# A change to a kernel

A Trainium2 kernel in raw Bass. Each change is traced through the code before it is run; then its result is given, and at the end why.

## The inputs

From the reference program:

~~~python
D_MODEL = 1024
BATCH = 1
SEQ = 512
DEPTH = 1
N_MIXERS = 3
NORM_EPS = 1e-6
RW_HEAD = 64
RW_HEADS = D_MODEL // RW_HEAD
RW_WIDTH = RW_HEADS * RW_HEAD
RW_DECAY_RANK = 64
RW_AAA_RANK = 64
RW_VRES_RANK = 32
RW_GN_EPS = 64e-5
SSD_EXPAND = 2
SSD_WIDTH = SSD_EXPAND * D_MODEL
SSD_HEAD = 64
SSD_HEADS = SSD_WIDTH // SSD_HEAD
SSD_GROUPS = 8
SSD_STATE = 128
SSD_CONV = 4
SSD_CHUNK = 128
SSD_CONV_DIM = SSD_WIDTH + 2 * SSD_GROUPS * SSD_STATE
SB_HEAD = 64
SB_HEADS = D_MODEL // SB_HEAD
SB_WIDTH = SB_HEADS * SB_HEAD
SB_BLOCK = 128
SB_SCALE = 1.0 / math.sqrt(SB_HEAD)
CTX_LEN = 256
GRID_W = 64
F_WIDTH = D_MODEL // 2
F_GROUPS = 4
F_GROUP_DIM = F_WIDTH // F_GROUPS
HEAD_DIM = 64
NA_WIDTH = D_MODEL - F_WIDTH
NA_HEADS = NA_WIDTH // HEAD_DIM
MIX_WIDTH = F_WIDTH + NA_WIDTH
IN_COLS = 2 * F_WIDTH + 4 * NA_WIDTH
WIN_ROWS_MAX = 8
WIN_COLS = 16
EPS = 1e-6
NEG_INF = -1e30
_drawn_inputs = setup_inputs
def setup_inputs(seed=0):
    out = dict(first_inputs(seed))
    for name, value in second_inputs(seed + 1).items():
        if name != "x":
            out[name + "_2"] = value
    return out
def setup_inputs(seed=0):
    import zlib
    import numpy as np
    out = dict(_drawn_inputs(seed))
    spreads = {}
    factors = {'l0_w_up': 5.234,
     'l0_k_k': 3.035,
     'l0_gn_b': 8.0,
     'norm_g_2': 7.303,
     'b_ada_2': 3.648,
     'q_norm_g_2': 8.0,
     'k_norm_g_2': 8.0,
     'rel_bias_2': 46.808}
    for name, (base, spread) in spreads.items():
        noise = np.random.default_rng([zlib.crc32(name.encode()), seed]).standard_normal(out[name].shape)
        drawn = base * np.exp(spread * noise) if base else spread * noise
        out[name] = __import__('jax').numpy.asarray(drawn.astype(out[name].dtype))
    for name, factor in factors.items():
        out[name] = (out[name] * factor).astype(out[name].dtype)
    return out
~~~

## The kernel

This version passes the check below. Parts that the changes do not touch are left out, as marked.

~~~python
import math
from contextlib import ExitStack
import numpy as np
import concourse.bass as bass
from concourse import mybir
T, D, P = 512, 1024, 128
KT, NT = D // P, T // P
PAIRS, HEADS, HD = 8, 16, 64
BLK = 16
LEVELS = 2
CH, NE = 64, T // 64
BATCHES, UNITS = 4, 16
# ... lines 13 to 16 left out
CTX, NAH, GW, GH = 256, 8, 64, 8
# ... lines 18 to 21 left out
RB = 15 * 31
RBW = 7 * 31 + 32
RBPAD = 8
# ... lines 25 to 38 left out
def shape_constants():
    f = np.float32
    i, j = np.arange(P)[:, None], np.arange(P)[None, :]
    s, t = i % CH, j[:, 0:CH]
    strict, incl = (s < t).astype(f), (s <= t).astype(f)
    c = np.zeros((P, CONST_W), f)
    def put(name, a):
        at, w = CONST[name]
        c[:, at:at + w] = a
    put("ident", np.eye(P, dtype=f))
    put("heads", (i // HD == j // HD).astype(f))
    put("gram", np.concatenate([strict, incl], 1))
    levels = []
    for l in range(LEVELS):
        b = BLK << l
        even = np.concatenate([np.arange(a, a + b) for a in range(0, CH, 2 * b)])
        levels.append((s // b == even[None, :] // b + 1).astype(f))
    put("level", np.concatenate(levels, 1))
    put("ones", 1.0)
    put("blocks", (s // BLK == t // BLK).astype(f))
    put("reset", np.broadcast_to(np.arange(T) % CH > 0, (P, T)).astype(f))
    cl, key = np.arange(P)[:, None] // GH, np.arange(WIN)[None, :] // GH
    near = []
    for tile in (0, 1, 3):
        q, k = 16 * tile + cl, 16 * tile - 8 + key
        first = np.clip(q - 8, 0, GW - 16)
        near.append(np.where((k >= first) & (k < first + 16), 0.0, -1e30).astype(f))
# ... lines 66 to 75 stand in the diff
    MUL, ADD, SUB, MAX = ALU.mult, ALU.add, ALU.subtract, ALU.max
    stack = ExitStack()
# ... lines 78 to 84 stand in the diff
        class Room:
            def __init__(self, at, end):
                self.at, self.end = at, end
            def take(self, width, parts=P):
                at = self.at
                self.at += width
                assert self.at <= self.end, (self.at, self.end)
                return arena[0:parts, at:at + width]
# ... lines 93 to 103 left out
        def con(name):
            at, w = CONST[name]
            return CON[:, at:at + w]
# ... lines 107 to 113 left out
        def small(w):
            at = sm.at
            sm.at += w
            assert sm.at <= SMALL_W
            return SMALL[:, at:at + w]
# ... lines 119 to 126 left out
        MODS = small(48).rearrange("p (c k) -> p c k", k=2)
        GSC = small(16).rearrange("p (c k) -> p c k", k=2)
        CST = small(8)
        MXN = small(32)
        SUMS = small(80)
# ... lines 132 to 137 stand in the diff
        KB = roomA.take(4096).rearrange("p (c t) -> p c t", c=KT)
        ab_at = roomA.at
        AB = roomA.take(4096).rearrange("p (c t) -> p c t", c=KT)
        v_at = roomA.at
        V_ = roomA.take(4096)
        V = V_.rearrange("p (t n) -> p t n", t=NT)
        VC = V_.rearrange("p (e n) -> p e n", e=NE)
        ht_at = roomA.at
        HT_ = roomA.take(KT * 513)
        HT = HT_.rearrange("p (c t) -> p c t", c=KT)
        b0 = roomA.at
        DX = roomA.take(4096).rearrange("p (c t) -> p c t", c=KT)
        XI = [roomA.take(4096).rearrange("p (c t) -> p c t", c=KT) for _ in range(2)]
        GT = XI[1]
        as_mix = lambda at: arena[:, at:at + 4096].rearrange("p (c t) -> p c t", c=KT)
        MIXES = [AB, as_mix(v_at), XI[1], as_mix(v_at), XI[0], DX]
        XHI, XLO = [{m: [rounded(f"{n}{m}_{c}", at + c * T, T) for c in range(KT)] for m, at in places}
# ... lines 155 to 160 left out
        side = [slice(HD * i, HD * i + HD) for i in range(2)]
        SIGW, CSUM, E2, KMOD = [roomA.take(512) for _ in range(4)]
        SQ2 = [roomA.take(512) for _ in range(2)]
        root_b = roomA.take(520)
        ROOT = [roomA.take(512), root_b[:, 0:512]]
        E1 = root_b.rearrange("p (e t) -> p e t", e=NE)
# ... lines 167 to 174 stand in the diff
        GM = [arena[:, at:at + 1024].rearrange("p (h c n) -> p h c n", h=2, c=4)
              for at in (b0, b0 + 1024, b0 + 2048, b0 + 3072)]
        XS = arena[:, ht_at:ht_at + 1536].rearrange("p (g s c n) -> p g s c n", g=3, s=2, c=4)
# ... lines 178 to 186 left out
        YT = [yt3[:, 1024 * i:1024 * i + 1024] for i in range(3)] + [arena[:, xi0 + 2048:xi0 + 3072]]
        YG = [y.rearrange("p (c t) -> p c t", c=KT) for y in YT]
# ... lines 189 to 194 left out
        XNP = dlo.take(KT * PADT).rearrange("p (c t) -> p c t", c=KT)
        MIX = XNP[:, :, 0:T]
# ... lines 197 to 203 stand in the diff
        WX = arena[:, xr_at + 4096:xr_at + 6144].rearrange("p (k n) -> p k n", k=KT)
        QT = dlo.take(2048).rearrange("p (c t) -> p c t", c=4)
        CK = dlo.take(1024).rearrange("p (c t) -> p c t", c=4)
        KTP = dlo.take(4 * PADT).rearrange("p (c t) -> p c t", c=4)
        GX = dlo.take(1024)
        gate_flat = HT_[:, 0:4096]
        GATE = gate_flat.rearrange("p (c t) -> p c t", c=8)
        CX = gate_flat[:, 0:2048].rearrange("p (t n) -> p t n", t=2)
        CNT = gate_flat[:, 2048:4096].rearrange("p (c t) -> p c t", c=KT)
        CNJ = gate_flat[:, 2048:3072]
        X1 = arena[:, b0:b0 + 4096].rearrange("p (t n) -> p t n", t=NT)
        dhi = Room(b0 + 4096, END)
        VP = dhi.take(7 * 512).rearrange("p (t n) -> p t n", t=7)
# ... lines 217 to 224 stand in the diff
        W2LO = [rounded(f"w_out2_lo{i}", wr_at + 2048 * i, 2048) for i in range(3)]
        pr = dhi.at
        w2hi = [rounded(f"w_out2_hi{i}", at, 2048) for i, at in enumerate((pr, pr + 2048, b0 + 4096))]
# ... lines 228 to 232 left out
        DROOT = [GX[:, 0:512], dlo.take(512)]
        datt = Room(pr, END)
        PB = [datt.take(512) for _ in range(4)]
# ... lines 236 to 241 stand in the diff
        consts_here, ups_here, x_again, ctx_here, rel_here, wx_here = [
            sem(n) for n in ("consts_here", "ups_here", "x_again", "ctx_here", "rel_here", "wx_here")]
        x_here = [sem(f"x_here{t}") for t in range(NT)]
        out_stored = [sem(f"out_stored{i}") for i in range(4)]
        act_steps, dve_steps, pool_steps = sem("act_steps"), sem("dve_steps"), sem("pool_steps")
        act_phase, dve_phase, pool_phase = sem("act_phase"), sem("dve_phase"), sem("pool_phase")
        x_squared, x_scaled, mixed = sem("x_squared"), sem("x_scaled"), sem("mixed")
        k_scaled, k_squared, kk_done = sem("k_scaled"), sem("k_squared"), sem("kk_done")
        csum_ready, decays_ready, a_ready, kmod_ready, rk_ready, kappa_ready, bonus_done = [
            sem(n) for n in ("csum_ready", "decays_ready", "a_ready", "kmod_ready", "rk_ready", "kappa_ready",
                             "bonus_done")]
        xn_rounded, xn_split, weights_split_d = sem("xn_rounded"), sem("xn_split"), sem("weights_split_d")
        mx_rounded, mx_split, mx_split_d, w2_rounded, w2_split = [
            sem(n) for n in ("mx_rounded", "mx_split", "mx_split_d", "w2_rounded", "w2_split")]
        weights_rounded, weights_split, mix_rough, mix_rounded = [
            sem(n) for n in ("weights_rounded", "weights_split", "mix_rough", "mix_rounded")]
        vectors_ready, gate_tanh, c_tanh = [sem(n) for n in ("vectors_ready", "gate_tanh", "c_tanh")]
        y_zeroed, ab_ready, inverted, expanded = [sem(n) for n in ("y_zeroed", "ab_ready", "inverted", "expanded")]
        lt_back, inv_out = sem("lt_back"), sem("inv_out")
        lt_out = [sem(f"lt_out{i}") for i in range(2)]
        inv_back = [sem(f"inv_back{b}") for b in range(2)]
        mods_block, pv_done, sums_inverted = sem("mods_block"), sem("pv_done"), sem("sums_inverted")
        sums_spread = sem("sums_spread")
        mods_copied = sem("mods_copied")
        z_ready, y_ready, x_grown, x_added = [[sem(f"{n}{l}") for l in range(LEVELS)] for n in
                                              ("z_ready", "y_ready", "x_grown", "x_added")]
        rhs_ready, values_made, rhs_copied, sa_ready, sa_copied, v_beside, y_made, s_made, s_updated, y_copied = [
            sem(n) for n in ("rhs_ready", "values_made", "rhs_copied", "sa_ready", "sa_copied", "v_beside", "y_made", "s_made",
                             "s_updated", "y_copied")]
        centred, gn_squared, gn_sums, gn_root, y_normed, bv_ready, y_gated = [
            sem(n) for n in ("centred", "gn_squared", "gn_sums", "gn_root", "y_normed", "bv_ready", "y_gated")]
# ... lines 273 to 279 stand in the diff
        for first in (D, 0):
            stream += [cols(w_in, first + P * b, P) for b in range(KT)]
        stream += [cols(w_in, 2 * D + 256 * b, 256) for b in range(4)]
        split_g = len(stream)
        stream += [cols(w_in, 3 * D + P * b, P) for b in range(KT)]
        stream += [cols(w_ada, 256 * b, 256) for b in range(12)]
        stream += [cols(w_out, 256 * b, 256) for b in range(3)]
# ... lines 287 to 293 stand in the diff
        def block_view(n):
            _, k, w = stream[n]
            return WR[n % 3][:, 0:k * w].rearrange("p (k n) -> p k n", k=k)
        class Steps:
            def __init__(self, eng, s):
                self.eng, self.s, self.n = eng, s, 0
            def did(self, ins):
                ins.then_inc(self.s, 1)
                self.n += 1
# ... lines 303 to 307 left out
        where, uses = {}, [0] * 8
        block_key = {}
        def arrived(eng, key):
            b, n = where[key]
            eng.wait_ge(bank_full[b], n)
            return banks[b]
        def free(ins, key):
            ins.then_inc(bank_free[where[key][0]], 1)
        def stored(eng, key):
            b, n = where[key]
            eng.wait_ge(bank_free[b], n)
# ... lines 319 to 330 left out
        BESIDE = [("g2", c) for c in (4, 5, 6, 7, 0, 1, 2, 3)] + [("f", c) for c in range(4)]
# ... lines 332 to 334 left out
        def ends(i):
            return ((i + 1) * 3 * KT - 1) // A_PAIR
# ... lines 337 to 343 stand in the diff
        @block.tensor
        def _(pe):
            mm = nc.tensor.matmul
            taken = [0]
            def weights():
                n = taken[0]
                taken[0] += 1
                pe.wait_ge(weights_here[n % 3], 16 * (n // 3 + 1))
                return block_view(n)
# ... lines 353 to 359 left out
            def next_bank(key, n=6):
                turn[0] = (turn[0] + 1) % n
                return out_bank(key, turn[0])
            def full(ins, key):
                ins.then_inc(bank_full[where[key][0]], 1)
                block_key[taken[0] - 1] = key
            def split_weights():
                if taken[0] in SPLIT_A:
                    pe.wait_ge(weights_split, SPLIT_A.index(taken[0]) + 1)
                else:
                    pe.wait_ge(weights_split_d, SPLIT_D.index(taken[0]) + 1)
                weights()
                i = (taken[0] - 1) % 3
                return WLO[i], WHI[i]
            def split_product(o, w_lo, w_hi, x_lo, x_hi, k):
                wk = slice(k * P, (k + 1) * P)
                mm(o[:, :], w_hi[:, wk], x_hi, start=(k == 0), stop=False)
                mm(o[:, :], w_hi[:, wk], x_lo, start=False, stop=False)
                return mm(o[:, :], w_lo[:, wk], x_hi, start=False, stop=(k == KT - 1))
            def accumulate(o, lhs, rhs, n=KT):
                for k in range(n):
                    last = mm(o, lhs(k), rhs(k), start=(k == 0), stop=(k == n - 1))
                return last
# ... lines 383 to 397 left out
            for m, name in ((2, "k"), (3, "r")):
                for c in range(KT):
# ... lines 400 to 406 left out
                    if m == 3:
                        pe.wait_ge(k_squared, c + 1)
                        o = next_bank(("kss", c))
                        ins = mm(o[:, :], heads1, SQ2[c % 2], start=True, stop=True)
# ... lines 411 to 425 left out
            def first_l(c):
                pe.wait_ge(ab_ready, c + 1)
                o = [next_bank(("lt", c, h)) for h in range(2)]
                for j in range(NT):
                    at = slice(j * P, (j + 1) * P)
                    for h in range(2):
                        last = mm(o[h][:, at], AB[side[h], c, at], AR[side[h], 0, c, at], start=True, stop=True,
                                  skip_group_check=True)
                        if j == NT - 1:
                            last.then_inc(bank_full[where["lt", c, h][0]], 1)
            for c in range(KT):
                o = [next_bank((name, c)) for name in ("w", "a")]
# ... lines 438 to 466 stand in the diff
            others_done(pe, 1, None)
            def gram(g):
# ... lines 469 to 471 left out
                for i in range(4):
                    c = 4 * hb + i
                    for s in range(2):
                        for h in range(2):
                            src = (AB, KB)[s]
# ... lines 477 to 480 left out
            def turned(g):
# ... lines 482 to 484 left out
                for i in range(4):
                    for s in range(2):
                        for h in range(2):
                            src = (AB, KB)[s]
# ... lines 489 to 788 left out
            for p in range(PU + 2):
# ... lines 790 to 796 left out
                if p < PU:
# ... lines 798 to 822 stand in the diff
                for k in range(4):
                    stored(pe, ("yf", k))
                full(accumulate(o[:, :], lambda k: w[:, k, n * P:(n + 1) * P], lambda k: YF[:, k, :], 4), ("fo", n))
            for h in range(2):
# ... lines 827 to 829 left out
                full_ins.then_inc(bank_full[where["gx", h][0]], 1)
# ... lines 831 to 885 left out
        def _(act):
# ... lines 887 to 903 left out
            def round_weights(i):
                n = (SPLIT_A + SPLIT_D)[i]
                act.wait_ge(weights_here[n % 3], 16 * (n // 3 + 1))
                A(WHI[n % 3][:, :], WR[n % 3][:, 0:1024], ACT.Copy).then_inc(weights_rounded, 1)
            def round_mix(m, c):
                act.wait_ge(mix_rough, KT * nth_split[m] + c + 1)
                A(XHI[m][c][:, :], MIXES[m][:, c, :], ACT.Copy).then_inc(mix_rounded, 1)
# ... lines 911 to 937 left out
            def copy_l(c):
                for h in range(2):
# ... lines 940 to 945 left out
                    dst = bass.AP(lt_dram.tensor, at * NT * P * (P + 1), [[P, P], [P * (P + 1), NT], [1, P]])
                    act.dma_start(dst, LTS[h].rearrange("p (j t) -> p j t", j=NT)).then_inc(lt_out[h], 16)
# ... lines 948 to 957 stand in the diff
                act.dma_start(dst, XO.rearrange("p q s a b -> p (q s) (a b)")).then_inc(inv_out, 16)
            def fetch_inverse(b):
                act.wait_ge(inv_out, 16 * (b + 1))
                for q in range(2):
                    for s in range(2):
                        for h in range(2):
                            first = (4 * b + 2 * q + s) * P * BLK * BLK + h * 2 * T * BLK
                            src = bass.AP(inv_dram.tensor, first, [[BLK, CH], [CH * BLK, 2 * NE], [1, BLK]])
                            dst = XST[side[h], b, s, q * 2:q * 2 + 2].rearrange("p c e n -> p (c e) n")
                            act.dma_start(dst, src).then_inc(inv_back[b], 16)
            for c in range(KT):
# ... lines 969 to 977 left out
                A(E1[:, :, 1:CH + 1], csum, ACT.Exp, scale=-KAPPA)
# ... lines 979 to 1014 stand in the diff
                for h in range(2):
                    o = arrived(act, ("turn", g, h))
                    free(A(BK[:, g % 3, h], o[:, 0:256].rearrange("p (c n) -> p c n", c=4), ACT.Copy), ("turn", g, h))
            def copy_rhs(g):
                act.wait_ge(rhs_ready, g + 1)
                A(RH, rhs_out, ACT.Copy).then_inc(rhs_copied, 1)
            def copy_sa(g):
                act.wait_ge(sa_ready, g + 1)
                for h in range(2):
                    A(SAV[side[h], g % 2, :, h, :], sa_out[side[h]], ACT.Copy).then_inc(sa_copied, 1)
# ... lines 1025 to 1034 left out
            def take_y(j, h):
                o = arrived(act, ("yT", j, h))
                for i in range(4):
                    c = 4 * h + i
                    ins = A(YG[j][:, c, :], o[:, i * P:(i + 1) * P], ACT.Identity, bias=vec("gn_b", c),
                            scale=vec("gn_w", c))
                free(ins, ("yT", j, h))
            for g in range(-1, GROUPS + 4):
# ... lines 1043 to 1050 left out
                    copy_sa(g - 1)
                copy_mods(g, 1)
# ... lines 1053 to 1061 stand in the diff
                    take_y(g // 4 - 2, 1)
                j = g // 4 - 1
# ... lines 1064 to 1068 left out
                if g >= 6 and g % 4 == 2:
                    act.wait_ge(gn_sums, j + 1)
                    A(GST[:, 128 + 16 * j:144 + 16 * j], GST[:, 64 + 16 * j:80 + 16 * j], ACT.Sqrt, bias=gn_eps,
                      scale=1.0 / HD).then_inc(gn_root, 1)
# ... lines 1073 to 1083 left out
            def take_x1(t):
                for h in range(2):
                    o = arrived(act, ("xT", t, h))
                    for i in range(4):
                        c = 4 * h + i
                        dst = XNP[:, c, HD:HD + T].rearrange("p (col r) -> p r col", r=GH)[:, 2 * t:2 * t + 2, :]
# ... lines 1090 to 1141 left out
            root(len(ITEMS) - 1)
            def take_beside(i):
# ... lines 1144 to 1150 stand in the diff
                for i in beside_at(p - 1, ends):
                    take_beside(i)
                if p == PU:
                    break
                for n in (2 * p, 2 * p + 1):
                    act.wait_ge(masked, n + 1)
# ... lines 1157 to 1162 left out
            def round_mx(c):
                A(MXHI[c][:, :], MIX[:, c, :], ACT.Copy).then_inc(mx_rounded, 1)
            def round_w2(i):
# ... lines 1166 to 1182 stand in the diff
                round_mx(c)
                if c == 1:
# ... lines 1185 to 1189 left out
        def _(dve):
            TT, TS, STT = nc.vector.tensor_tensor, nc.vector.tensor_scalar, nc.vector.scalar_tensor_tensor
# ... lines 1192 to 1212 left out
            def split_mix(m, c):
                dve.wait_ge(mix_rounded, KT * nth_split[m] + c + 1)
                TT(XLO[m][c][:, :], MIXES[m][:, c, :], XHI[m][c][:, :].bitcast(f32), SUB).then_inc(mixed, 1)
# ... lines 1216 to 1239 left out
            def gate(cc):
                dve.wait_ge(gate_tanh, cc + 1)
                free(STT(GT[:, cc, :], SQ2[cc % 2], 1.0, arrived(dve, ("g", cc))[:, :], ADD, MUL), ("g", cc))
            PARTS = [(1, 5), (5, 8), (8, 11), (11, 13), (13, 15), (15, 16)]
            def solve(b, part):
                xo = XO[:, :, 0]
                if part == 0:
                    if b:
                        dve.wait_ge(inv_out, 16 * b)
                    own.own(nc.vector.memset(xo, 0.0))
                    own.did(nc.vector.memset(xo.rearrange("p q a b -> p q (a b)")[:, :, 0:BLK * BLK:BLK + 1], 1.0))
                    dve.wait_ge(lt_back, 32 * (b + 1))
                    own.wait()
# ... lines 1253 to 1259 stand in the diff
            dve.wait_ge(kk_done, KT)
            for c in range(KT):
# ... lines 1262 to 1268 left out
                TT(csum, csum, MID[:, 0:NE].unsqueeze(2).broadcast_to([P, NE, CH]), SUB).then_inc(csum_ready, 1)
                stored(dve, ("a", c))
                TS(AB[:, c, :], AB[:, c, :], 0.5, 0.5, MUL, ADD).then_inc(a_ready, 1)
# ... lines 1272 to 1277 left out
                own.did(STT(a8, a8, -1.0, E1[:, :, 0:CH], MUL, MUL))
                own.did(TT(F[:, c, 0:NE - 1], E1[:, 0:NE - 1, CH], MID[:, NE + 1:2 * NE], MUL))
# ... lines 1280 to 1294 stand in the diff
            def mask_gram(g, h):
                o = arrived(dve, ("gram", g, h)).rearrange("p (c n) -> p c n", c=4)
                free(TT(GM[g % 4][:, h], o, gram_mask.unsqueeze(1).broadcast_to([P, 4, 2 * CH]), MUL), ("gram", g, h))
# ... lines 1298 to 1304 left out
            def add_x(g, l):
                dve.wait_ge(x_grown[l], g + 1)
                b = BLK << l
                for w in range(0 if l < LEVELS - 1 else 1, 2):
                    x = halves2(XS[:, g % 3, w], b, w)
                    ins = TT(x, x, corners[l][w].rearrange("p c (m b) -> p c m b", b=b), ADD)
# ... lines 1311 to 1350 left out
            for g in range(-1, GROUPS + 4):
                now, nxt, old = 0 <= g < GROUPS, g + 1 < GROUPS, 0 < g <= GROUPS
                turning = g in (8, 12, 16)
                if nxt:
# ... lines 1355 to 1373 stand in the diff
                    finish_y(g // 4 - 2, 0)
                    finish_y(g // 4 - 2, 1)
# ... lines 1376 to 1378 left out
                if g >= 6 and g % 4 == 2:
                    dve.wait_ge(gn_squared, j + 1)
                    nc.vector.tensor_reduce(stat(1, j), heads_of(SQ), AX.X, ADD).then_inc(gn_sums, 1)
# ... lines 1382 to 1419 left out
            def split_w(i):
                n = SPLIT_D[i]
                dve.wait_ge(weights_rounded, len(SPLIT_A) + i + 1)
                TT(WLO[n % 3][:, :], WR[n % 3][:, 0:1024], WHI[n % 3][:, :].bitcast(f32), SUB)\
                    .then_inc(weights_split_d, 1)
# ... lines 1425 to 1440 left out
            scale_heads(len(ITEMS) - 1)
            def gate_beside(i):
# ... lines 1443 to 1448 stand in the diff
                if n >= 4:
                    arrived(dve, ("pt", n - 4))
# ... lines 1451 to 1473 left out
            def gate_out(qt):
# ... lines 1475 to 1477 left out
                ins = TT(RGATE, GATE[:, 4:8, qt * P:(qt + 1) * P], r, MUL)
# ... lines 1479 to 1482 left out
                dst = MIX[:, 4:8, :].rearrange("p c (r col) -> p c col r", r=GH)[:, :, 16 * qt:16 * qt + 16, :]
                for i in range(4):
                    ins = STT(dst[:, i], o[:, i], 0.5, g[:, i], MUL, MUL)
# ... lines 1486 to 1499 stand in the diff
                    gate_out(p // 4 - 1)
                if 1 <= p < PU + 1:
                    copy_turned_probs(2 * p - 2)
                    copy_turned_probs(2 * p - 1)
# ... lines 1504 to 1510 stand in the diff
            def split_mx(c):
                dve.wait_ge(mx_rounded, 4 + c + 1)
# ... lines 1513 to 1521 stand in the diff
            for h in range(2):
                free(nc.vector.tensor_copy(GX[:, 512 * h:512 * h + 512], arrived(dve, ("gx", h))[:, :]), ("gx", h))
# ... lines 1524 to 1534 left out
        def _(pool):
            TT, TS = nc.gpsimd.tensor_tensor, nc.gpsimd.tensor_scalar
            own = Steps(pool, pool_steps)
            def split_w(i):
                n = SPLIT_A[i]
                pool.wait_ge(weights_rounded, i + 1)
                TT(WLO[n % 3][:, :], WR[n % 3][:, 0:1024], WHI[n % 3][:, :].bitcast(f32), SUB)\
                    .then_inc(weights_split, 1)
# ... lines 1543 to 1545 left out
            for c in range(KT):
                pool.wait_ge(a_ready, c + 1)
                TS(KMOD, AB[:, c, :], vec("k_a", c), NKA[:, c:c + 1], MUL, ADD).then_inc(kmod_ready, 1)
# ... lines 1549 to 1554 left out
                TT(RKT, KB[:, c, :], AR[:, 1, c, :], MUL).then_inc(rk_ready, 1)
# ... lines 1556 to 1564 stand in the diff
            arrived(pool, "bonus")
# ... lines 1566 to 1642 left out
def kernel(**inputs):
# ... lines 1644 to 1651 left out
    mixed = np.arange(D).reshape(PAIRS // 2, 2, 2, HD)[:, :, ::-1].transpose(0, 2, 1, 3).reshape(-1)
# ... lines 1653 to 1655 left out
    parts = [rows(g["l0_norm"])] + [rows(mu[i]) for i in range(6)]
    parts += [rows(g["l0_" + n]) for n in ("w0", "a0", "k_k", "k_a", "r_k")]
# ... lines 1658 to 1666 stand in the diff
        "w_in2": g["w_in_2"][0], "w_four": g["w_four_2"][0],
        "rel_bias": np.pad(g["rel_bias_2"][0][:, ::-1].reshape(NAH, RB), ((0, 0), (RBPAD, RBPAD))),
# ... lines 1669 to 1675 left out
    lt_dram = nc.dram_tensor("lt_dram", (HEADS * NT * (P + 1), P), mybir.dt.float32, kind="Internal").ap()
    inv_dram = nc.dram_tensor("inv_dram", (BATCHES * 2 * P, BLK * BLK), mybir.dt.float32, kind="Internal").ap()
# ... lines 1678 to 1680 left out
~~~

## The check

Each version is built for the chip and then run in the instruction-level simulator with its race detector on. The run must end, and the outputs must be finite and agree with the reference within bounds. A version can fail by a data race, a semaphore race, a deadlock, NaN or inf, wrong values, a read of memory that it has not written, or a refusal by the build. The simulator fills memory that was never written with NaN and refuses most reads of bytes that still belong to an earlier tile. The race detector takes semaphore waits and drains, with what follows from them, as order. Queue order serves between TensorE's matmuls and transposes, except in the row-tile case below; on another engine it does not order a compute instruction's write after an earlier compute instruction's read, whatever the distance. It also counts as data races, when nothing orders them, two engines on one PSUM bank and 32-partition quadrant, reads included; two matmuls from different row tiles of one tiling mode into one bank and quadrant; and two Pool instructions in which different Q7 cores both read or both write the same 16 partitions, the cores being counted from each operand's start partition. A wait on an engine's compute instruction covers its earlier compute instructions. Most reads of SBUF or PSUM bytes last written under another tensor's name are refused, padding included.

## Change 1, to the kernel above

~~~diff
--- before.py
+++ after.py
@@ -66,10 +66,13 @@
     w = 2 * np.pi * ((i * j) % P) / P
     put("dft128", np.concatenate([np.cos(w), np.sin(w)], 1) / 256.0)
     put("eps", np.array([[NORM_EPS, GN_EPS, HD * NORM_EPS]], f))
-    order = np.array([r * GW + col for col in range(GW) for r in range(GH)])
-    w = 2 * np.pi * ((order[:, None] * order[None, :]) % T) / T
-    return c, np.cos(w).astype(f), (-np.sin(w)).astype(f), np.concatenate(near, 1)
-def rwkv_then_grid_block(nc, x, vecs, consts, cos_t, nsin_t, near, w_in, w_up, a_up, w_out,
+    at = np.concatenate([np.arange(GH, GH + 252), np.arange(1, 4), [0]])
+    w = 2 * np.pi * (((at % GH * GW + at // GH)[:, None] * np.arange(T // 2 + 1)[None, :]) % T) / T
+    dft = np.zeros((T // 2 + P, T))
+    dft[0:T // 2] = np.concatenate([np.cos(w), -np.sin(w[:, 1:T // 2])], 1)
+    dft[T // 2, 0:T // 2 + 1] = 1.0 - 2.0 * (np.arange(T // 2 + 1) % 2)
+    return c, dft.astype(f), np.concatenate(near, 1)
+def rwkv_then_grid_block(nc, x, vecs, consts, dft_t, near, w_in, w_up, a_up, w_out,
                          ctx_x, w_ada, w_in2, w_four, rel_bias, w_out2, out, lt_dram, inv_dram):
     f32, f32r = mybir.dt.float32, mybir.dt.float32r
     ALU, ACT, AX = mybir.AluOpType, mybir.ActivationFunctionType, mybir.AxisListType
@@ -78,7 +81,7 @@
     with stack:
         def sem(name):
             return stack.enter_context(nc.semaphore(name))
-        END, SMALL_W = 53208, 648
+        END, SMALL_W = 53208, 652
         arena_byte = (nc.sbuf_base + 31) // 32 * 32
         arena = stack.enter_context(nc.sbuf_tensor("arena", [P, END], f32))
         banks = [stack.enter_context(nc.psum_tensor(f"bank{b}", [P, 512], f32)) for b in range(8)]
@@ -132,6 +135,7 @@
         HVEC = small(2 * KT)
         NKA = small(KT)
         MXN2 = small(4)
+        U256 = small(4)
         base = (fixed.at + 7) // 8 * 8
         roomA = Room(base, END)
         AR = roomA.take(8192).rearrange("p (s c t) -> p s c t", s=2, c=KT)
@@ -167,8 +171,9 @@
         RKT = ROOT[0]
         xi0 = b0 + 4096
         LTS = [roomA.take(512) for _ in range(2)]
+        ltb_1 = roomA.take(512)
         XST = arena[:, xi0:xi0 + 2048].rearrange("p (b s c e n) -> p b s c e n", b=2, s=2, c=4, e=NE)
-        LTB = arena[:, xi0 + 2048:xi0 + 2560].rearrange("p (q a b) -> p q a b", q=2, a=BLK)
+        LTB = [a.rearrange("p (q a b) -> p q a b", q=2, a=BLK) for a in (arena[:, xi0 + 2048:xi0 + 2560], ltb_1)]
         XO = arena[:, xi0 + 2560:xi0 + 3584].rearrange("p (q s a b) -> p q s a b", q=2, s=2, a=BLK)
         XTMP = arena[:, xi0 + 3584:xi0 + 4096]
         SQ = arena[:, xi0 + 3072:xi0 + 4096]
@@ -197,7 +202,9 @@
         xn_at = dlo.at
         xn_flat = dlo.take(4096)
         XN = xn_flat.rearrange("p (t n) -> p t n", t=NT)
-        UC = xn_flat.rearrange("p (t s n) -> p t s n", t=NT, s=2)
+        UC = xn_flat[:, 0:2048].rearrange("p (s t n) -> p s t n", s=2, t=2)
+        UCS = xn_flat[0:1, 2048:2560]
+        SINES = xn_flat[:, 2560:3584].rearrange("p (g n) -> p g n", g=4)
         OUTB = [xn_flat[:, 512 * i:512 * i + 512].rearrange("p (j n) -> p j n", j=2) for i in range(4)]
         xr_at = dlo.at
         XR = arena[:, xr_at:xr_at + 4096].rearrange("p (t n) -> p t n", t=NT)
@@ -217,8 +224,12 @@
         XNHI, XNLO = [[rounded(f"{n}{c}", at + c * T, T) for c in range(KT)]
                       for n, at in (("xn_hi", xn_at), ("xn_lo", v_at))]
         ut_at = dhi.at
-        UT = dhi.take(2048).rearrange("p (c t) -> p c t", c=4)
-        YF = UT
+        yf_flat = dhi.take(2048)
+        YF = yf_flat.rearrange("p (c t) -> p c t", c=4)
+        UE, UO = [yf_flat[:, 1024 * i:1024 * i + 1024].rearrange("p (c t) -> p c t", c=4) for i in range(2)]
+        def turned_round(a):
+            (step, n), = a.ap[1:]
+            return bass.AP(a.tensor, a.offset + step * (n - 1), [list(a.ap[0]), [-step, n]])
         BM = dhi.take(3 * NAH * WIN).rearrange("p (v h n) -> p v h n", v=3, h=NAH)
         MXHI, MXLO = [[rounded(f"{n}{c}", (v_at if c < 4 else ut_at + 2048) + 2048 * lo + c % 4 * T, T)
                        for c in range(KT)] for n, lo in (("mix_hi", 0), ("mix_lo", 1))]
@@ -236,6 +247,7 @@
         PT = [datt.take(512) for _ in range(4)]
         RGATE = GX[:, 0:512].rearrange("p (c n) -> p c n", c=4)
         RSUM = GX[:, 512:1024]
+        FIN = DROOT[1]
         bank_full = [sem(f"bank_full{b}") for b in range(8)]
         bank_free = [sem(f"bank_free{b}") for b in range(8)]
         weights_here = [sem(f"weights_here{s}") for s in range(3)]
@@ -273,7 +285,8 @@
         n2_root, cn_root, cn_ready, xn_ready, mods_ready, pads_ready, gdiag_ready = [
             sem(n) for n in ("n2_root", "cn_root", "cn_ready", "xn_ready", "mods_ready", "pads_ready", "gdiag_ready")]
         qk_squared, qk_done = sem("qk_squared"), sem("qk_done")
-        gate2_tanh, bm_ready, masked, out_ready = [sem(n) for n in ("gate2_tanh", "bm_ready", "masked", "out_ready")]
+        gate2_tanh, bm_ready, masked, out_ready, folded, sines_out = [
+            sem(n) for n in ("gate2_tanh", "bm_ready", "masked", "out_ready", "folded", "sines_out")]
         def cols(w, a, n):
             return w.rearrange("(k p) n -> p k n", p=P)[:, :, a:a + n], w.shape[0] // P, n
         stream = [cols(w_in, 4 * D, P)]
@@ -287,7 +300,7 @@
         stream += [cols(w_in2, a + 256 * b, 256) for a in (1536, 2048) for b in range(2)]
         split_d = len(stream)
         stream += [cols(w_in2, a + P * b, P) for a in (1536, 1024, 2560, 512, 0) for b in range(4)]
-        stream += [cols(cos_t, 0, 512), cols(nsin_t, 0, 512), cols(w_four, 0, 512)]
+        stream += [cols(dft_t, 0, 512), cols(w_four, 0, 512)]
         stream += [cols(w_out2, 256 * b, 256) for b in range(4)]
         SPLIT_A = list(range(1, 1 + 2 * KT)) + list(range(split_g, split_g + KT))
         SPLIT_D = list(range(split_d, split_d + 20))
@@ -337,7 +350,7 @@
         def beside_at(p, pair_of):
             return [i for i in range(len(BESIDE)) if pair_of(i) == p]
         MODS_BY = {g: {} for g in range(-1, GROUPS + 4)}
-        for n, (g, k) in enumerate([(0, 0), (0, 1), (0, 2), (1, 0), (1, 1), (1, 2), (2, 0), (2, 1), (3, 0), (3, 1), (4, 1), (5, 1),
+        for n, (g, k) in enumerate([(0, 0), (0, 1), (1, 0), (1, 1), (2, 0), (2, 1), (3, 0), (3, 1), (4, 0), (4, 1), (5, 0), (5, 1),
                                     (6, 1)]):
             MODS_BY[g][k] = n
         block = stack.enter_context(nc.Block())
@@ -438,29 +451,29 @@
                 for s, name in ((0, "w"), (1, "a")):
                     mm(o[s][:, :], UPS[side[s], c * P:(c + 1) * P], LOW[side[s], :], start=True, stop=True)\
                         .then_inc(bank_full[where[name, c][0]], 1)
-                if c < 4:
+                if c % 2 == 0:
                     w = weights()
-                pe.wait_ge(mixed, KT * (5 if c < 4 else 6))
-                for h in range(2):
-                    if c < 4:
-                        o = next_bank(("v", c, h))
-                        for i in range(2):
-                            t = 2 * h + i
-                            last = accumulate(o[:, i * 256:(i + 1) * 256], lambda k: XI[0][:, k, t * P:(t + 1) * P],
-                                              lambda k: w[:, k, :])
-                        full(last, ("v", c, h))
-                    else:
-                        cc = 2 * (c - 4) + h
-                        lo, hi = split_weights()
-                        o = next_bank(("g", cc))
-                        for k in range(KT):
-                            last = split_product(o, lo, hi, XLO[5][k][:, :], XHI[5][k][:, :], k)
-                        full(last, ("g", cc))
+                pe.wait_ge(mixed, KT * 5)
+                b, h = divmod(c, 2)
+                o = next_bank(("v", b, h))
+                for i in range(2):
+                    t = 2 * h + i
+                    last = accumulate(o[:, i * 256:(i + 1) * 256], lambda k: XI[0][:, k, t * P:(t + 1) * P],
+                                      lambda k: w[:, k, :])
+                full(last, ("v", b, h))
                 if c >= 1:
                     bonus(c - 1)
                     first_l(c - 1)
             bonus(KT - 1)
             first_l(KT - 1)
+            for c in range(KT):
+                lo, hi = split_weights()
+                o = next_bank(("g", c))
+                for k in range(KT):
+                    if c == 0:
+                        pe.wait_ge(mixed, KT * 5 + k + 1)
+                    last = split_product(o, lo, hi, XLO[5][k][:, :], XHI[5][k][:, :], k)
+                full(last, ("g", c))
             for b in range(8):
                 if uses[b]:
                     pe.wait_ge(bank_free[b], uses[b])
@@ -798,25 +811,32 @@
                     beside(p)
                 if p >= 5 and p % 4 == 1:
                     turn_sums(p // 4 - 1)
-            for t in range(NT):
-                for gp in range(2):
-                    stored(pe, ("f", 2 * gp))
-                    stored(pe, ("f", 2 * gp + 1))
-                    o = next_bank(("uc", t, gp))
-                    for i in range(2):
-                        last = mm(o[:, i * 256:(i + 1) * 256], UT[:, 2 * gp + i, t * P:(t + 1) * P], con("dft128"),
-                                  start=True, stop=True)
-                    last.then_inc(bank_full[where["uc", t, gp][0]], 1)
-            dft = [weights(), weights()]
+            cos128, sin128 = con("dft128")[:, 0:P], con("dft128")[:, P:2 * P]
+            pe.wait_ge(folded, 4)
+            for t in range(2):
+                for i, (u, wave) in enumerate(((UE, cos128), (UO, sin128))):
+                    o = next_bank(("uc", i, t))
+                    for g in range(4):
+                        last = mm(o[:, g * P:(g + 1) * P], u[:, g, t * P:(t + 1) * P], wave, start=True, stop=True)
+                    last.then_inc(bank_full[where["uc", i, t][0]], 1)
+            o = next_bank("uc256")
+            for g in range(4):
+                last = mm(o[0:1, g * P:(g + 1) * P], U256[:, g:g + 1], cos128, start=True, stop=True)
+            last.then_inc(bank_full[where["uc256"][0]], 1)
+            dft = weights()
+            half = T // 2 + 1
             for g in range(4):
                 o = next_bank(("yf", g))
-                for s in range(2):
-                    for t in range(NT):
-                        stored(pe, ("uc", t, g // 2))
-                        last = mm(o[:, :], UC[:, t, s, g * P:(g + 1) * P], dft[s][:, t, :], start=(s == 0 and t == 0),
-                                  stop=(s == 1 and t == NT - 1))
+                at = slice(g * P, (g + 1) * P)
+                for t in range(2):
+                    stored(pe, ("uc", 0, t))
+                    mm(o[:, 0:half], UC[:, 0, t, at], dft[:, t, 0:half], start=(t == 0), stop=False)
+                stored(pe, "uc256")
+                mm(o[:, 0:half], UCS[:, at], dft[0:1, 2, 0:half], start=False, stop=True)
+                for t in range(2):
+                    stored(pe, ("uc", 1, t))
+                    last = mm(o[:, half:T], UC[:, 1, t, at], dft[:, t, half:T], start=(t == 0), stop=(t == 1))
                 full(last, ("yf", g))
-            block_key[taken[0] - 2] = ("yf", 3)
             w = weights()
             for n in range(4):
                 o = next_bank(("fo", n))
@@ -948,10 +968,8 @@
             def fetch_blocks(q):
                 for h in range(2):
                     act.wait_ge(lt_out[h], 32 * (q + 1))
-                if q >= 2:
-                    act.wait_ge(inverted, q // 2)
                 src = bass.AP(lt_dram.tensor, q * UNITS * P * (P + 1), [[BLK * (P + 1), P], [P, BLK], [1, BLK]])
-                act.dma_start(LTB[:, q % 2], src).then_inc(lt_back, 16)
+                act.dma_start(LTB[q // 2][:, q % 2], src).then_inc(lt_back, 16)
             def store_inverse(b):
                 act.wait_ge(inverted, b + 1)
                 dst = bass.AP(inv_dram.tensor, b * 4 * P * BLK * BLK, [[BLK * BLK, P], [P * BLK * BLK, 4], [1, BLK * BLK]])
@@ -979,36 +997,39 @@
                 A(E2, CSUM, ACT.Exp, scale=KAPPA)
                 A(E1[:, :, 0], MID[:, 0:NE], ACT.Exp, scale=KAPPA)
                 A(MID[:, NE:2 * NE], MID[:, 0:NE], ACT.Exp, scale=-KAPPA).then_inc(decays_ready, 1)
-                for h in range(2):
-                    if c < 4:
-                        o = arrived(act, ("v", c, h))
-                        vh = VC[side[1 - c // 2], 4 * h:4 * h + 4, c % 2 * 256:c % 2 * 256 + 256]
-                        for s in range(2):
-                            ins = A(vh.rearrange("p (i s) n -> p i s n", s=2)[:, :, s, :],
-                                    o[side[s], :].rearrange("p (i n) -> p i n", i=2), ACT.Copy)
-                        free(ins, ("v", c, h))
-                    else:
-                        cc = 2 * (c - 4) + h
-                        o = arrived(act, ("g", cc))
-                        if cc >= 2:
-                            stored(act, ("g", cc - 2))
-                        A(SQ2[cc % 2], o[:, :], ACT.Tanh, scale=0.5).then_inc(gate_tanh, 1)
-                if c < 4:
-                    round_mix(5, 2 * c)
-                    round_mix(5, 2 * c + 1)
-                if 3 <= c < 7:
-                    round_weights(2 * KT + 2 * (c - 3))
-                    round_weights(2 * KT + 2 * (c - 3) + 1)
-                if c in (4, 5):
-                    fetch_blocks(c - 4)
+                b, h = divmod(c, 2)
+                o = arrived(act, ("v", b, h))
+                vh = VC[side[1 - b // 2], 4 * h:4 * h + 4, b % 2 * 256:b % 2 * 256 + 256]
+                for s in range(2):
+                    ins = A(vh.rearrange("p (i s) n -> p i s n", s=2)[:, :, s, :],
+                            o[side[s], :].rearrange("p (i n) -> p i n", i=2), ACT.Copy)
+                free(ins, ("v", b, h))
+                round_mix(5, c)
                 if c >= 1:
                     copy_l(c - 1)
+                if c >= 6:
+                    round_weights(2 * KT + c - 6)
             copy_l(KT - 1)
+            for q in range(2):
+                fetch_blocks(q)
+            def take_gate(c):
+                o = arrived(act, ("g", c))
+                if c >= 2:
+                    stored(act, ("g", c - 2))
+                A(SQ2[c % 2], o[:, :], ACT.Tanh, scale=0.5).then_inc(gate_tanh, 1)
+            for c in range(KT):
+                if c + 2 < KT:
+                    round_weights(2 * KT + c + 2)
+                take_gate(c)
+                if c == 0:
+                    for q in (2, 3):
+                        fetch_blocks(q)
+                if c == 3:
+                    store_inverse(0)
+                if c == 5:
+                    fetch_inverse(0)
             A(CST[:, 0:1], CST[:, 4:5], ACT.Copy).then_inc(act_phase, 1)
-            store_inverse(0)
-            fetch_blocks(2)
-            fetch_blocks(3)
-            fetch_inverse(0)
+            store_inverse(1)
             others_done(act, 1, act_phase)
             arrived(act, "bonus")
             def copy_turned(g):
@@ -1053,9 +1074,7 @@
                 copy_mods(g, 2)
                 if old:
                     copy_y(g - 1)
-                if g == 0:
-                    store_inverse(1)
-                if g == 1:
+                if g == -1:
                     fetch_inverse(1)
                 if turning:
                     take_y(g // 4 - 2, 0)
@@ -1144,7 +1163,9 @@
                 name, c = BESIDE[i]
                 o = arrived(act, (name, c))
                 if name == "f":
-                    free(A(UT[:, c, :], o[:, :], ACT.Copy), (name, c))
+                    if c:
+                        act.wait_ge(folded, c)
+                    free(A(FIN, o[:, :], ACT.Copy), (name, c))
                 else:
                     A(GATE[:, c, :], o[:, :], ACT.Tanh, scale=0.5).then_inc(gate2_tanh, 1)
             for p in range(PU + 1):
@@ -1166,17 +1187,15 @@
                 n = len(stream) - 4 + i
                 act.wait_ge(weights_here[n % 3], 16 * (n // 3 + 1))
                 A(W2HI[i][:, :], WR[n % 3], ACT.Copy).then_inc(w2_rounded, 1)
-            for t in range(NT):
-                for gp in range(2):
-                    o = arrived(act, ("uc", t, gp)).rearrange("p (g s n) -> p g s n", g=2, s=2)
-                    dst = UC[:, t, :, gp * 256:(gp + 1) * 256].rearrange("p s (g n) -> p g s n", g=2)
-                    free(A(dst, o, ACT.Copy), ("uc", t, gp))
+            for t in range(2):
+                for i in range(2):
+                    free(A(UC[:, i, t, :], arrived(act, ("uc", i, t))[:, :], ACT.Copy), ("uc", i, t))
+            free(A(UCS, arrived(act, "uc256")[0:1, :], ACT.Copy), "uc256")
             for g in range(4):
-                free(A(YF[:, g, :], arrived(act, ("yf", g))[:, :], ACT.Copy), ("yf", g))
-                if g == 0:
-                    stored(act, ("at", 3))
-                    for c in range(4, KT):
-                        round_mx(c)
+                A(SINES[:, g, 1:T // 2], arrived(act, ("yf", g))[:, T // 2 + 1:T], ACT.Copy).then_inc(sines_out, 1)
+            stored(act, ("at", 3))
+            for c in range(4, KT):
+                round_mx(c)
             round_w2(0)
             for c in range(4):
                 stored(act, ("fo", c))
@@ -1253,7 +1272,7 @@
                 for i in range(*PARTS[part]):
                     tmp = XTMP[:, 0:2 * i * i].rearrange("p (q k j) -> p q k j", q=2, k=i)
                     own.own(TT(tmp, xo[:, :, 0:i, 0:i].rearrange("p q j k -> p q k j"),
-                               LTB[:, :, 0:i, i].unsqueeze(2).broadcast_to([P, 2, i, i]), MUL))
+                               LTB[b][:, :, 0:i, i].unsqueeze(2).broadcast_to([P, 2, i, i]), MUL))
                     own.own(nc.vector.tensor_reduce(xo[:, :, i, 0:i], tmp, AX.X, ADD))
                 if part == 5:
                     nc.vector.tensor_copy(XO[:, :, 1], xo.rearrange("p q a b -> p q b a")).then_inc(inverted, 1)
@@ -1280,15 +1299,14 @@
                 dve.wait_ge(rk_ready, c + 1)
                 r8 = AR[:, 1, c, :].rearrange("p (e t) -> p e t", e=NE)
                 TT(r8, r8, E1[:, :, 1:CH + 1], MUL).then_inc(ab_ready, 1)
-                if c >= 4:
-                    gate(2 * (c - 4))
-                    gate(2 * (c - 4) + 1)
-                if c < 4:
-                    split_mix(5, 2 * c)
-                    split_mix(5, 2 * c + 1)
-                if c in (5, 6):
-                    for part in range(3):
-                        solve(0, 3 * (c - 5) + part)
+                split_mix(5, c)
+            for b in range(2):
+                for part in range(6):
+                    solve(b, part)
+                    if part in (1, 2, 4):
+                        gate(3 * b + (1, 2, 4).index(part))
+            gate(6)
+            gate(7)
             free(nc.vector.tensor_copy(BON, arrived(dve, "bonus")[:, 0:64]), "bonus")
             nc.vector.tensor_copy(CST[:, 1:2], CST[:, 5:6]).then_inc(dve_phase, 1)
             others_done(dve, 1, dve_phase)
@@ -1355,19 +1373,13 @@
                     mask_z(g + 1, 0)
                 if now:
                     mask_z(g, 1)
-                if g < 1:
-                    solve(1, 3 * g + 3)
                 if nxt:
                     add_x(g + 1, 0)
                 if now:
                     add_x(g, 1)
-                if g < 1:
-                    solve(1, 3 * g + 4)
                 if g + 2 < GROUPS:
                     for h in range(2):
                         mask_gram(g + 2, h)
-                if g < 1:
-                    solve(1, 3 * g + 5)
                 if old:
                     update(g - 1)
                 if turning:
@@ -1443,6 +1455,25 @@
                 c = BESIDE[i][1]
                 dve.wait_ge(gate2_tanh, i + 1)
                 free(STT(GATE[:, c, :], GATE[:, c, :], 1.0, arrived(dve, ("g2", c))[:, :], ADD, MUL), ("g2", c))
+            def fold(i):
+                c = BESIDE[i][1]
+                stored(dve, ("f", c))
+                o = FIN
+                for at, first, last in ((0, GH, GH + 251), (252, 1, 3)):
+                    n = last - first + 1
+                    mirror = T + GH - 1 - last if at == 0 else GH - last
+                    a, b = o[:, first:first + n], turned_round(o[:, mirror:mirror + n])
+                    TT(UE[:, c, at:at + n], a, b, ADD)
+                    TT(UO[:, c, at:at + n], a, b, SUB)
+                nc.vector.tensor_copy(UE[:, c, 255:256], o[:, 0:1])
+                nc.vector.tensor_copy(U256[:, c:c + 1], o[:, 4:5]).then_inc(folded, 1)
+            def spread_waves(g):
+                dve.wait_ge(sines_out, g + 1)
+                o = arrived(dve, ("yf", g))
+                a, b = o[:, 1:T // 2], SINES[:, g, 1:T // 2]
+                TT(YF[:, g, 1:T // 2], a, b, ADD)
+                TT(turned_round(YF[:, g, T // 2 + 1:T]), a, b, SUB)
+                free(nc.vector.tensor_copy(YF[:, g, 0:T // 2 + 1:T // 2], o[:, 0:T // 2 + 1:T // 2]), ("yf", g))
             def mask_scores(n):
                 qt, h = divmod(n, NAH)
                 o = arrived(dve, ("s", n))
@@ -1486,14 +1517,14 @@
                     if i < 3:
                         own.did(ins)
                 free(ins, ("at", qt))
+            own.did(nc.vector.memset(UO[:, :, 255:256], 0.0))
             dve.wait_ge(bm_ready, 1)
             for p in range(PU + 3):
                 if p < PU:
                     mask_scores(2 * p)
                     mask_scores(2 * p + 1)
                 for i in beside_at(p - 1, ends):
-                    if BESIDE[i][0] == "g2":
-                        gate_beside(i)
+                    gate_beside(i) if BESIDE[i][0] == "g2" else fold(i)
                 if p >= 4 and p % 4 == 0:
                     invert_sums(p // 4 - 1)
                 if p >= 6 and p % 4 == 2:
@@ -1504,7 +1535,8 @@
                 for i in beside_at(p + 1, begins):
                     if i >= 2:
                         split_w(8 + i)
-            arrived(dve, ("yf", 3))
+            for g in range(4):
+                spread_waves(g)
             for h in range(2):
                 TT(GDIAG[h].rearrange("p (c n) -> p c n", c=4), ident.unsqueeze(1).broadcast_to([P, 4, P]),
                    MODS[:, 16 + 4 * h:20 + 4 * h, 0:1].broadcast_to([P, 4, P]), MUL).then_inc(gdiag_ready, 1)
@@ -1513,9 +1545,9 @@
                 TT(MXLO[c][:, :], MIX[:, c, :], MXHI[c][:, :].bitcast(f32), SUB).then_inc(mx_split_d, 1)
             for n in range(4):
                 stored(dve, ("g2", n))
-                o = arrived(dve, ("fo", n)).rearrange("p (col r) -> p col r", r=GH)
-                free(STT(MIX[:, n, :].rearrange("p (r col) -> p col r", r=GH), o, 0.5,
-                         GATE[:, n, :].rearrange("p (col r) -> p col r", r=GH), MUL, MUL), ("fo", n))
+                o = arrived(dve, ("fo", n)).rearrange("p (r col) -> p r col", r=GH)
+                free(STT(MIX[:, n, :].rearrange("p (r col) -> p r col", r=GH), o, 0.5,
+                         GATE[:, n, :].rearrange("p (col r) -> p r col", r=GH), MUL, MUL), ("fo", n))
                 if n:
                     split_mx(n - 1)
             split_mx(3)
@@ -1556,9 +1588,10 @@
                 pool.wait_ge(decays_ready, c + 1)
                 pool.wait_ge(rk_ready, c + 1)
                 TT(KB[:, c, :], KB[:, c, :], E2, MUL).then_inc(kappa_ready, 1)
-                if 3 <= c < 7:
-                    split_w(2 * KT + 2 * (c - 3))
-                    split_w(2 * KT + 2 * (c - 3) + 1)
+                if c >= 6:
+                    split_w(2 * KT + c - 6)
+            for c in range(2, KT):
+                split_w(2 * KT + c)
             pool.wait_ge(kappa_ready, KT)
             TT(CST[:, 3:4], CST[:, 6:7], CST[:, 6:7], ADD).then_inc(pool_phase, 1)
             others_done(pool, 1, pool_phase)
@@ -1658,9 +1691,9 @@
     parts += [rows(g["l0_" + n][mixed]) for n in ("gn_w", "gn_b")]
     parts += [rows(g["c_2"]), rows(g["c_ctx_2"]), rows(g["norm_g_2"]), rows(g["b_ada_2"][0])]
     parts += [np.tile(g["q_norm_g_2"][0], 2)[:, None], np.tile(g["k_norm_g_2"][0], 2)[:, None]]
-    consts, cos_t, nsin_t, near = shape_constants()
+    consts, dft_t, near = shape_constants()
     arrays = {
-        "x": g["x"][0], "vecs": np.concatenate(parts, 1), "consts": consts, "cos_t": cos_t, "nsin_t": nsin_t,
+        "x": g["x"][0], "vecs": np.concatenate(parts, 1), "consts": consts, "dft_t": dft_t,
         "near": near,
         "w_in": w_in1, "w_up": g["l0_w_up"], "a_up": g["l0_a_up"], "w_out": w_out1,
         "ctx_x": g["ctx_2"][0], "w_ada": g["w_ada_2"][0],
~~~

### Trace

1. Hunks in order:
- Constants: `cos_t` and `nsin_t` become one `dft_t` [384, 512].
- `SMALL_W` 648→652, for `U256` [P,4].
- `ltb_1` (512 words); `LTB` becomes a list of two buffers.
- `UC`, `UCS`, `SINES` laid in `xn_flat`.
- `UE`, `UO`, `YF` share `yf_flat`; `turned_round` builds reversed views.
- `FIN = DROOT[1]`; semaphores `folded`, `sines_out`.
- Stream: one block fewer; `MODS_BY` rescheduled.
- PE: v products spread over eight trips, g products after the loop; new DFT on half the waves.
- ACT: `fetch_blocks` loses its `inverted` wait; gates, fetches and stores of the inverse move into a `take_gate` loop.
- `take_beside` writes `FIN`; ACT copies of `uc`, `uc256` and sines.
- DVE: `solve` for both batches moves before the phase end; `fold`, `spread_waves`, and the final gating's layout.
- Pool: `split_w` moves. Host arguments follow.

2. Fold algebra. Token index is i = 8·col + r and its time is 64r + col. For i ≥ 8 the mirror is 519 − i: i = 8 gives 511, i = 259 gives 260. The code has n = 252 and `mirror = T + GH - 1 - last` = 260, reversed, which agrees. For i = 1..3 it takes 5..7 reversed, also right. Index 0 goes to slot 255 and index 4 (time 256) to `U256`; row 256 of `dft` is 1 − 2(k%2). The widths are 257 + 255 = 512. The output is in natural order, and the changed `(r col)` view of `fo` with a transposed view of `GATE` agrees with that. Values close.

3. Single `FIN` buffer. ACT writes it for c ≥ 1 after `act.wait_ge(folded, c)`; DVE reads it after `stored(dve, ("f", c))`, which is ACT's `free` on the copy. Order runs both ways. `UO[:, :, 255:256]` is zeroed by DVE before the folds, and PE's `pe.wait_ge(folded, 4)` covers it.

4. Bank `yf`: do ACT and DVE read one bank at once? ACT reads columns 257..511 and increments `sines_out`; DVE does `dve.wait_ge(sines_out, g + 1)` before its first read, and its last copy frees the bank. No overlap. `YF` overwrites `UE`/`UO` only after `arrived(dve, ("yf", g))`. All `uc` matmuls precede that on PE, and the Trainium skill says matmuls complete in program order. The second group's `start=True` clears bits in the bank after the first group has stopped, and clears no data. `spread_waves` has one PSUM input per instruction, so it is legal.

5. `UCS` is written and read on partition 0 alone; `SINES` is written and read at 1..255. Both are under arena's name. The DFT block takes 3·512 = 1536 words of a slot that held 2048.

6. Stream slots. Counts: 1+16+4+8+12+3+4 = 48, then 20 split blocks, so `dft` is 68, `w_four` 69 and `w_out2` 70..73 instead of 71..74. The printed readers use `n % 3` from `len(stream) - 4 + i`, so they follow. The removed `block_key[taken[0] - 2]` served the second DFT block, which is gone.

7. Space: `roomA` grows by 512 words and small by 4, possibly padded to 8. The takes that `base` and the rooms rest on stand partly in omitted lines, so the total cannot be formed.

8. Gate weights. ACT rounds 16 and 17 at c = 6, 7, then c + 2 in the gate loop. At c = 1 it rounds block 24 into slot 0, which held block 21. `take_gate(0)` has already seen g 0 arrive, so the slot's rounded copy is free. Pool splits in the same order and PE's `weights_split` indices match.

9. Progress of the gate loop. DVE does solve(0) with gates 0, 1, 2, then solve(1) with 3, 4, 5, then 6, 7. `take_gate(3)` needs gate 1 stored, which lies inside solve(0). `store_inverse(0)` follows it and waits `inverted` ≥ 1. DVE's `wait_ge(inv_out, 16)` in solve(1) is met by that store. `take_gate(5)` needs gate 3, after solve(1) part 1, whose `inv_out` was stored at c = 3. No cycle.

10. `XI[0]` reuse. `XO` is zeroed after `split_mix(5, 7)`, which waits for ACT's `round_mix(5, 7)`, itself after `arrived` of ("v", 3, 1). PE's reads of `XI[0]` are therefore finished before `XO`, `LTB` and `XST` are written.

11. `fetch_blocks` and `lt_back`. Before, q ≥ 2 waited `act.wait_ge(inverted, q // 2)`: fetches 2 and 3 left only after solve(0) had completed, hence after DVE's wait for 32. That wait protected the shared `LTB` and also separated the counts of `lt_back`. Now `LTB[q // 2]` gives two buffers, so the buffer reason is gone. Is the count still separated?

12. The increments: every `act.dma_start(LTB[q // 2][:, q % 2], src).then_inc(lt_back, 16)` goes to the one semaphore `lt_back = sem("lt_back")`. The wait is `dve.wait_ge(lt_back, 32 * (b + 1))`, so 32 for b = 0. ACT's order is: `copy_l(7)`; fetches 0 and 1; `round_weights(18)`; `take_gate(0)`; fetches 2 and 3. What ACT waits for between fetch 1 and fetch 2 is `weights_here`, `arrived` of ("g", 0), and `lt_out` ≥ 96; before fetch 3 it waits for `lt_out` ≥ 128.

13. Does any of those follow from `lt_back` ≥ 32? g 0 on PE needs `mixed` ≥ 48, from DVE's `split_mix` before solve, and Pool's `weights_split`, which needs ACT's rounding from the c = 6 trip. `lt_out` is the store side from `copy_l`, all issued earlier. `stored` in `take_gate` starts only at c = 2, so gate 0 (after solve part 1) is not awaited. Nothing in the chain passes through DVE's wait.

14. So four DMAs may be in flight with 64 increments pending. A wait for 32 can be met by, say, 8 engines' increments from each of four DMAs, or by fetches 2 and 3 alone. The Trainium skill's DMA page describes exactly this: DMAs in flight sharing a semaphore let a wait pass before the earlier one has landed, and completion is not FIFO per issuing engine. Issuing all four from ACT does not order them. DVE's solve(0) could then read `LTB[0]` half landed, a data race following from the same cause.

15. Other shared counts: `inv_out` for b = 1 is issued after `inverted` ≥ 2, which follows DVE's wait for 16; `inv_back` has one semaphore per b. These stay separate.

16. Weighing: arithmetic, PSUM sharing, gate order and buffer reuse hold in the printed lines. The fault is `lt_back`: the removed wait on `inverted` was the only order between DVE's first wait and fetches 2 and 3. It exists on every schedule as a missing order, early in the kernel. The forecast is that the detector reports a wait on `lt_back` that different increments can meet; the unsynchronised read of `LTB[0]` is its companion.

Verdict before the run: it fails with a semaphore race (chance of passing: 10 in 100).

### Result

The version failed with a semaphore race.

~~~text
SemaphoreRace: Activation (I-6336) increments semaphore 171:lt_back from 32 to 48 and is not ordered after DVE (I-7408)'s wait for it >= 32, which can be met by Activation (I-6326) (incremented it to 16), Activation (I-6329) (incremented it to 32) and also by Activation (I-6329) (incremented it to 32) and this update: on hardware the wait may pass after either.
~~~

## Trying a fix

Steps 11 to 14 found it. I-7408 is the wait for 32 in `solve(0, 0)`; I-6326 and I-6329, the updates to 16 and 32, are fetches 0 and 1; the update from 32 to 48 is fetch 2. Each batch needs its own count; restoring the `inverted` wait would undo the second buffer.

~~~diff
--- before.py
+++ after.py
@@ -270,5 +270,5 @@
         vectors_ready, gate_tanh, c_tanh = [sem(n) for n in ("vectors_ready", "gate_tanh", "c_tanh")]
         y_zeroed, ab_ready, inverted, expanded = [sem(n) for n in ("y_zeroed", "ab_ready", "inverted", "expanded")]
-        lt_back, inv_out = sem("lt_back"), sem("inv_out")
+        lt_back, inv_out = [sem(f"lt_back{b}") for b in range(2)], sem("inv_out")
         lt_out = [sem(f"lt_out{i}") for i in range(2)]
         inv_back = [sem(f"inv_back{b}") for b in range(2)]
@@ -970,5 +970,5 @@
                     act.wait_ge(lt_out[h], 32 * (q + 1))
                 src = bass.AP(lt_dram.tensor, q * UNITS * P * (P + 1), [[BLK * (P + 1), P], [P, BLK], [1, BLK]])
-                act.dma_start(LTB[q // 2][:, q % 2], src).then_inc(lt_back, 16)
+                act.dma_start(LTB[q // 2][:, q % 2], src).then_inc(lt_back[q // 2], 16)
             def store_inverse(b):
                 act.wait_ge(inverted, b + 1)
@@ -1268,5 +1268,5 @@
                     own.own(nc.vector.memset(xo, 0.0))
                     own.did(nc.vector.memset(xo.rearrange("p q a b -> p q (a b)")[:, :, 0:BLK * BLK:BLK + 1], 1.0))
-                    dve.wait_ge(lt_back, 32 * (b + 1))
+                    dve.wait_ge(lt_back[b], 32)
                     own.wait()
                 for i in range(*PARTS[part]):
~~~

Each `lt_back` semaphore now receives exactly two increments of 16, so a wait for 32 needs both fetches of its own batch, and no other update can meet it. The patch takes one more semaphore; `lt_back` had number 171, and the names printed after it likely leave room below 256. An omitted use of the old name would break the build. A second fault in the large change, such as the new spectrum code or `FIN`, is the larger risk; none shows in the printed lines. Chance of passing: 77 in 100.

The patched version passed the check.

The pass confirms that two counts of 32 close the reported race and that the rest of the change holds under the check; the patched version was not run on a chip. The patch cures the fault and gives up no overlap, only one more semaphore. "Each batch needs its own count" is too strong: fetches 2 and 3 placed after `store_inverse(0)` would be ordered too. "Would undo the second buffer" understates it: the old wait at `c == 0` would deadlock, since `gate(1)` inside solve 0 needs the next `take_gate`.

## Why change 1 failed

The rule is the checker's: among DMA increments on one semaphore, one that a `>=` wait does not count must be ordered after that wait, or after the increments that it counts. Fetches 2 and 3 had neither order.

Before the change, `act.wait_ge(inverted, q // 2)` held them, and `store_inverse(0)`, with its own wait for `inverted` >= 1, stood before them in ACT's stream.

On a chip, the Trainium skill's DMA page says, DMAs in flight on one semaphore can satisfy a wait before the earlier one has landed, so `LTB[0]` could be read half filled (not run).

The trace in hindsight. The trace's forecast was right; steps 11 to 14 decided it and hold on the point.

Step 16 is false in "the removed wait on `inverted` was the only order": the earlier ACT stream also ran `store_inverse(0)`, which waits for `inverted` >= 1, before `fetch_blocks(2)`. The change lost both.

The half-landed read of `LTB[0]` in step 14 belongs to the same fault; the patched version does not have it. Step 3 did not examine earlier users of `DROOT[1]` before the first `FIN` write, which lie in left-out lines. Step 7 could form no total; the patched version builds and passes, so the space suffices.

Step 6 is false where it says that the removed `block_key[taken[0] - 2]` served the second DFT block: after `dft = [weights(), weights()]` that index is the first, the cosine block 68, and `full` keys the second at `taken[0] - 1`. With one DFT block left, `full` alone is enough, so nothing turns on it.

Step 1 is loose in two places, and the verdict does not rest on them. Fetches 0 and 1 stand before the `take_gate` loop and `store_inverse(1)` stands after it. On DVE only `solve(1, ...)` moves before the phase end; all of solve 0 already stood there.

To carry over. When a change double-buffers DMA destinations and drops the wait that spaced the DMAs, check whether their shared completion semaphore still has each later increment ordered after the earlier wait or after the increments which that wait counts. If not, restore such an order where it cannot deadlock, or give each awaited group its own semaphore.
